# Transformer layer with three attentions and a mixture-of-experts block

A Trainium2 kernel in Tile, and a series of changes to it. Each change is traced through the code, then its result is given.

The kernel computes the attention stages, routes every token to experts, and fetches the routed rows into eight tiles of `acc`, taken in four groups of two. The expert loop then makes sixteen passes of two experts each: one-hot matmuls gather tokens into `X`, matmuls fill `H` in `hps`, the scalar and vector engines form `sg`, and `combine` adds the result to `acc` through `cps`. Expert weights stream through a ring of 16 chunks, and `general()` handles rows beyond the 64 slots per expert inside one runtime `tc.If`, whose contents are scheduled as a unit. `finish` and `last_norm` normalise the rows and scatter them to the output. Tile derives all semaphores from the accesses, and each tag's slots are handed on when the last access to the earlier tile is over.

## The inputs

The reference program's inputs, by name, type and shape:

~~~text
x_prompt: float32 [1, 512, 1024]
x_sample: float32 [8, 8, 1024]
cache_swa_k: float32 [1, 8, 1024, 8, 64]
cache_swa_v: float32 [1, 8, 1024, 8, 64]
state_gla: float32 [1, 8, 4, 64, 128]
cache_mem_k: float32 [1, 8, 256, 4, 256]
cache_mem_v: float32 [1, 8, 256, 4, 256]
mem_prompt: float32 [1, 256, 1024]
g_norm1: float32 [1, 1024]
w_in: float32 [1, 1024, 3088]
w_gk2: float32 [1, 16, 256]
b_gk: float32 [1, 256]
g_gla_out: float32 [1, 128]
w_out: float32 [1, 1024, 1024]
g_norm2: float32 [1, 1024]
g_mem: float32 [1, 1024]
w_cq: float32 [1, 1024, 1024]
w_mk: float32 [1, 1024, 1024]
w_mv: float32 [1, 1024, 1024]
w_co: float32 [1, 1024, 1024]
g_norm3: float32 [1, 1024]
w_gr: float32 [1, 1024, 4]
b_gr: float32 [1, 4]
w_er: float32 [1, 1024, 32]
b_er: float32 [1, 32]
w_e1: float32 [1, 32, 1024, 512]
w_e3: float32 [1, 32, 1024, 512]
w_e2: float32 [1, 32, 512, 1024]
g_final: float32 [1024]
~~~

## The kernel

This version passes the check below. Parts that the changes do not touch are left out, as marked.

~~~python
import math
from contextlib import ExitStack
from itertools import chain
import numpy as np
import concourse.bass as bass
import concourse.tile as tile
from concourse import mybir
from concourse._compat import with_exitstack
F32 = mybir.dt.float32
F32R = mybir.dt.float32r
BF16 = mybir.dt.bfloat16
U8 = mybir.dt.uint8
I32 = mybir.dt.int32
AF = mybir.ActivationFunctionType
OP = mybir.AluOpType
AX = mybir.AxisListType
PSUM = bass.MemoryType.PSUM
T = 576
NP_ = 512
D = 1024
KT = 8
NEG = -1.0e30
EPS = 1e-6
CHUNK_A, CHUNK_B = 11, 5
PAY = 24
LATE = 3
CUT = 128
KV = 4
OC = 2
CKV = 5
PTB = 1
QKL = ((1, 3, 5), (1, 3, 5))
HPS = 2
WST = 3
PB = 4
PTD = 4
DEP = 4
PLAN = ['. x x x x x x x', 'VW x . x x x . x', 'V W . x x x . x', 'V W . x x . . .', 'V']
LEVELS = (32, 16, 8, 4, 2, 1)
SLOPES = [2.0 ** (-8.0 * (h + 1) / 8) for h in range(8)]
KEEP = [j for j in range(512) if j % 16 < 8] + list(range(512, 1024))
def _ln_count(d):
    d = np.asarray(d)
    c = ((d >= 0) & (d <= 128)).astype(np.float64)
    c += (d >= 0) & (d <= 512) & (d % 4 == 0)
    c += (d >= 0) & (d <= 2048) & (d % 16 == 0)
    return np.where(c > 0, np.log(np.maximum(c, 1)), NEG)
# ... lines 48 to 92 left out
    def feat(m):
        return ca(m.T.reshape(KT, 128, m.shape[0]).transpose(1, 0, 2))
    def stat(w):
        n = w.shape[1] // 128
        return ca(w.reshape(KT, 128, n, 128).transpose(2, 1, 0, 3))
    def mov(w):
        n = w.shape[1] // 256
        return ca(w.reshape(2, 4, 128, n, 256).transpose(3, 0, 2, 1, 4))
# ... lines 101 to 138 left out
OUTS = {
# ... lines 140 to 154 left out
def body(ctx: ExitStack, tc: tile.TileContext, I, O, dbg=None):
    nc = tc.nc
    pe, ve, ac, gp, sy = nc.tensor, nc.vector, nc.scalar, nc.gpsimd, nc.sync
    def pool(stack, name, bufs=1, side=None, **kw):
        if side is not None:
            kw["side"] = side
        return stack.enter_context(tc.tile_pool(name=name, bufs=bufs, **kw))
    ac.preload_act_table_set("natural_log_exp_and_others")
    const = pool(ctx, "const")
    gmoe = const.tile([128, 2, 8], F32, name="gmoe")
    ident = const.tile([128, 128], F32, name="ident")
    cs2 = const.tile([128, 145], F32, name="cs2")
    iota, ids, base, tiles8 = cs2[:, 0:128], cs2[:, 128:133], cs2[:, 133:137], cs2[:, 137:145]
    def rsqrt(out, in_, n):
        ac.activation(out, in_, AF.Ln, bias=eps[0:out.shape[0], 0:1], scale=1.0 / n)
        return ac.activation(out, out, AF.Exp, scale=-0.5)
# ... lines 171 to 174 left out
    def one():
        return sm.tile([128, 512], F32, name="sm")
    def pjt():
        return pj.tile([128, 512], F32, name="pj")
# ... lines 179 to 181 left out
    gcol = rpool.tile([128, 3, 8], F32, name="gcol")
    eps = rpool.tile([128, 1], F32, name="eps")
    ve.memset(eps, EPS)
    cst = rpool.tile([128, C_END], F32, name="cst")
    ones = cst[:, C_ON:C_ON + 128]
    lmask = rpool.tile([128, 512], U8, name="lmask")
    def acts():
        out = []
        for part in ("hi", "lo"):
            t = [hilo.tile([128, 4, T], F32R, name=f"{part}{i}") for i in range(2)]
            out.append([t[k // 4][:, k % 4] for k in range(KT)])
        return out
    def wload(src, shape=(128, 8, 128)):
        w = wpool.tile(list(shape), F32, name="wst", bufs=WST)
        sy.dma_start(w.rearrange("p a b -> p (a b)"), src.rearrange("p a b -> p (a b)"))
        return w
    def wparts(w, cuts=1, space=None):
        hi, lo = ((space or wpool).tile(list(w.shape), F32R, name=name, bufs=2) for name in ("whi", "wlo"))
        n = w.shape[1] // cuts
        for s in (slice(i * n, i * n + n) for i in range(cuts)):
            ac.activation(hi[:, s], w[:, s], AF.Copy)
            ve.tensor_tensor(lo[:, s], w[:, s], hi[:, s].bitcast(F32), op=OP.subtract)
        return hi, lo
    def wsplit(src, shape=(128, 8, 128), space=None):
        return wparts(wload(src, shape), 1, space)
    def split_tile(x, hi, lo, g=None):
        if g is None:
            ins = ac.activation(hi, x, AF.Copy)
            ve.tensor_tensor(lo, x, hi.bitcast(F32), op=OP.subtract)
        else:
            ins = ac.activation(hi, x, AF.Copy, scale=g)
            ve.scalar_tensor_tensor(lo, x, g, hi.bitcast(F32), op0=OP.mult, op1=OP.subtract)
        return ins
    def sumsq(acc, x, k, s):
        if k == 0:
            ac.activation(acc, x, AF.Square)
        else:
            ac.activation(s, x, AF.Square)
            ve.tensor_tensor(acc, acc, s, op=OP.add)
    def norm_cols(acc, n, R, new):
        for c0 in range(0, n, 288):
            c1 = min(n, c0 + 288)
            p = new()[:, 0:c1 - c0]
            pe.matmul(p, lhsT=ones, rhs=acc[:, c0:c1], start=True, stop=True)
            rsqrt(R[:, c0:c1], p, D)
    def norm_rows(acc, n, R, new):
        nt = -(-n // 128)
        p = new()
        for i in range(nt):
            m = min(128, n - i * 128)
            pe.matmul(p[0:m, i:i + 1], lhsT=acc[:, i * 128:i * 128 + m], rhs=ones[:, 0:1], start=True, stop=True,
                      skip_group_check=True)
        for a, b, m in ((0, n // 128, 128), (n // 128, nt, n % 128)):
            if b > a:
                rsqrt(R[0:m, a:b], p[0:m, a:b], D)
    def proj_stat_steps(w, xhi, xlo, n, evac):
        for c0 in range(0, n, 288):
            c = slice(c0, min(n, c0 + 288))
            p = pjt()[:, 0:c.stop - c0]
            for k in range(KT):
                for s, (a, b) in enumerate(((w[0], xhi), (w[0], xlo), (w[1], xhi))):
                    pe.matmul(p, lhsT=a[:, k], rhs=b[k][:, c], start=(k == 0 and s == 0), stop=(k == KT - 1 and s == 2))
            if evac:
                evac(c, p)
            yield c, p
    def proj_stat(*a):
        return list(proj_stat_steps(*a))
    def proj_mov_steps(blocks, xhi, xlo, n, evac):
        nt = -(-n // 128)
        for cc, src in enumerate(blocks):
            w = src.shape[-1]
            if w > 256:
                outs = [one()[:, 0:w] for _ in range(nt)]
            else:
                outs = [o[:, c:c + w] for o in [pjt() for _ in range(0, nt, 2)] for c in (0, 256)]
            for kh in range(2):
                whi, wlo = wsplit(src[kh], (128, 4, w), gl if w > 256 else None)
                for i in range(nt):
                    m = min(128, n - i * 128)
                    head, tail = (True, True) if w > 256 else (i % 2 == 0, i % 2 == 1 or i == nt - 1)
                    for k in range(4):
                        xk = kh * 4 + k
                        for s, (a, b) in enumerate(((xhi, whi), (xhi, wlo), (xlo, whi))):
                            pe.matmul(outs[i][0:m], lhsT=a[xk][:, i * 128:i * 128 + m], rhs=b[:, k, :],
                                      start=(kh == 0 and k == 0 and s == 0 and head),
                                      stop=(kh == 1 and k == 3 and s == 2 and tail), skip_group_check=True)
                if kh == 0:
                    yield
# ... lines 270 to 273 left out
    def proj_mov(*a):
        for _ in proj_mov_steps(*a):
            pass
    R1 = rpool.tile([128, T], F32, name="R1")
    R1t = rpool.tile([128, 5], F32, name="R1t")
    xhi, xlo = acts()
    with ExitStack() as st:
        xp = pool(st, "xp", side="right")
        xT = xp.tile([128, KT, T], F32, name="xT")
        w01, w01hi, w01lo = (xp.tile([128, 2, KT, 128], t, name=name) for name, t in (
            ("w01", F32), ("w01hi", F32R), ("w01lo", F32R)))
        cols = [slice(0, 288), slice(288, T)]
        pieces = {0: slice(0, 1), 1: slice(1, 2), 2: slice(2, 4), 4: slice(4, 6), 6: slice(6, 8)}
        for k in range(KT):
            s = pieces.get(k)
# ... lines 289 to 292 left out
            if k == 0:
                sy.dma_start(gcol, I["gcol"][:, 0:3])
                sy.dma_start(xT[:, k, cols[1]], I["xT"][:, k, cols[1]])
            else:
                sy.dma_start(xT[:, k], I["xT"][:, k])
        w2 = wload(I["w_qka"][2])
# ... lines 299 to 302 left out
        lm = xp.tile([128, 512], F32, name="lm")
        sy.dma_start(lm, I["lmask"])
        i_lm = gp.tensor_copy(lmask, lm)
        acc = xp.tile([128, T], F32, name="acc")
        qp = [[(c, one()[:, 0:288]) for c in cols] for n in range(2)]
        for k in range(KT):
            s = pieces.get(k)
            if s:
                ac.activation(w01hi[:, :, s], w01[:, :, s], AF.Copy)
                ve.tensor_tensor(w01lo[:, :, s], w01[:, :, s], w01hi[:, :, s].bitcast(F32), op=OP.subtract)
            for c in cols if k == 0 else [slice(0, T)]:
                if (k, c.start) == (0, 0):
                    ve.tensor_scalar(xhi[k][:, c], xT[:, k, c], gcol[:, 0, k:k + 1], None, op0=OP.mult)
                    ve.scalar_tensor_tensor(xlo[k][:, c], xT[:, k, c], gcol[:, 0, k:k + 1], xhi[k][:, c].bitcast(F32),
                                            op0=OP.mult, op1=OP.subtract)
                else:
                    split_tile(xT[:, k, c], xhi[k][:, c], xlo[k][:, c], gcol[:, 0, k:k + 1])
            for s, (a, b) in enumerate(((w01hi, xhi), (w01hi, xlo), (w01lo, xhi))):
                for n in range(2):
                    for c, p in qp[n]:
                        pe.matmul(p, lhsT=a[:, n, k], rhs=b[k][:, c], start=(k == 0 and s == 0),
                                  stop=(k == KT - 1 and s == 2))
        qp.append(proj_stat(wparts(w2), xhi, xlo, T, None))
        for k in range(KT):
            sumsq(acc, xT[:, k], k, xp.tile([128, T], F32, name="sqt", bufs=2))
# ... lines 328 to 332 left out
    qbT = kvb.tile([128, 4, T], F32, name="qbT")
    kbT = kvb.tile([128, 4, T], F32, name="kbT")
    vb = kvb.tile([128, 5, 512], F32, name="vb")
    oap = pool(kst, "oap")
    oaT = oap.tile([128, 4, T], F32, name="oaT")
    gst = ExitStack()
    gl = pool(gst, "gla", side="right")
    qkaT = gl.tile([128, 4, T], F32, name="qkaT")
    va = gl.tile([128, 5, 512], F32, name="va")
    gT = gl.tile([128, 4, T], F32, name="gT")
    lrT = gl.tile([17, T], F32, name="lrT")
    wgk = gl.tile([17, 256], F32, name="wgk")
    ggla = gl.tile([128, 1], F32, name="ggla")
    lrt = gl.tile([128, 5, 16], F32, name="lrt")
    s0 = gl.tile([128, 2, 8, 128], F32, name="s0")
    wr = rpool.tile([128, KT, 36], F32, name="wr")
    br = rpool.tile([128, 36], F32, name="br")
# ... lines 350 to 362 left out
    def ev_va(cc, i, m, p):
        ac.activation(va[0:m, i, cc * 256:cc * 256 + 256], p[:, 0:256], AF.Copy, scale=R1t[0:m, i:i + 1])
        if cc == 0:
            ve.tensor_scalar(lrt[0:m, i], p[:, 256:272], R1t[0:m, i:i + 1], None, op0=OP.mult)
    def ev_gT(n):
        def ev(c, p):
            g = gT[:, n, c]
            ve.tensor_tensor(g, p, R1[:, c], op=OP.mult)
            u = gl.tile([128, 288], F32, name="su", bufs=2)
            ac.activation(u, g, AF.Exp, scale=-1.0)
            ac.activation(u, u, AF.Ln, bias=ones[:, 0:1])
            ac.activation(u, u, AF.Exp, scale=-1.0)
            ve.scalar_tensor_tensor(g, g, ggla[:, 0:1], u, op0=OP.mult, op1=OP.mult)
        return ev
    def ev_qkb(n):
        if n < 4:
            return lambda c, p: ve.scalar_tensor_tensor(qbT[:, n, c], p, -0.125, R1[:, c], op0=OP.mult, op1=OP.mult)
        return lambda c, p: ve.tensor_tensor(kbT[:, n - 4, c], p, R1[:, c], op=OP.mult)
    def queries_keys():
        for n in (0, 4, 1, 5, 2, 6, 3, 7):
            yield from proj_stat_steps(wsplit(I["w_qkb"][n]), xhi, xlo, T, ev_qkb(n))
    def run(steps):
        for _ in steps:
            pass
    qk_steps = queries_keys()
    def gla_gates():
        la = gl.tile([128, 5, 256], F32, name="la", tag="lat")
# ... lines 390 to 396 left out
        for i in range(5):
# ... lines 398 to 400 left out
            u = gl.tile([128, 288], F32, name="su", bufs=2)[0:m, 0:256]
# ... lines 402 to 416 left out
    bT = gl.tile([128, 2, T], F32, name="bT")
    ql = [gl.tile([128, T], F32, name=f"ql{i}") for i in range(2)]
    kl = [gl.tile([128, T], F32, name=f"kl{i}") for i in range(2)]
    qz = gl.tile([128, 576], F32, name="qz")
# ... lines 421 to 424 left out
    def gla(hp):
        q, k, b = qkaT[:, hp], qkaT[:, 2 + hp], bT[:, hp]
        vcol = [slice((2 * hp + hh) * 128, (2 * hp + hh + 1) * 128) for hh in range(2)]
        kp = gl.tile([128, T], F32, name="kp")
# ... lines 429 to 434 left out
        eb = gl.tile([128, T], F32, name="eb")
        ac.activation(eb, b, AF.Exp)
        qe = gl.tile([128, T], F32, name="qe")
        ve.tensor_tensor(qe, eb, q, op=OP.mult)
        kt = gl.tile([128, 5, 128], F32, name="kt")
# ... lines 440 to 452 left out
        S = gl.tile([128, 9, 128], F32, name="S")
# ... lines 454 to 458 left out
        at = gl.tile([128, 2, 5, 128], F32, name="at", tag="lat")
        gp.memset(at, 0.0)
        for l, s in enumerate(LEVELS):
            W = 512 if s >= 8 else T
            d = gl.tile([128, T], F32, name="dl", bufs=2)
# ... lines 464 to 533 left out
        km = gl.tile([64, 8, 128], F32, name="km")
        gp.tensor_tensor(km, kt[0:64, 4, None, :].to_broadcast([64, 8, 128]),
                         cst[0:64, C_RM8:C_RM8 + 8, None].to_broadcast([64, 8, 128]), op=OP.mult)
        sn = gl.tile([128, 8, 128], F32, name="sn")
# ... lines 538 to 548 left out
    def gla_norm(src, nt):
        x = src[:, 0:nt * 128].rearrange("p (i c) -> p i c", c=128)
        o = gl.tile([128, 4, 128], F32, name="onrm", bufs=2)[:, 0:nt]
        ss = gl.tile([128, 4], F32, name="oss", bufs=2)[:, 0:nt]
# ... lines 553 to 573 left out
    mkT = mempool.tile([128, 8, 256], F32, name="mkT")
    mv = mempool.tile([128, 2, D], F32, name="mv")
# ... lines 576 to 578 left out
    pbias = dl.tile([128, 2, 512], F32, name="pbias")
    sbias = dl.tile([128, 1024], F32, name="sbias")
    qs_ = dl.tile([128, 4, 8, 32], F32, name="qs_")
    sy.dma_start(pbias, I["pbias"])
    gp.dma_start(sbias, I["sbias"])
    def dps_(tag, bufs):
        return dps.tile([128, 512], F32, name="dps_" + tag, bufs=bufs)
    def dil_parts(hp):
        if hp % 2:
            a, b = hilo.tile([128, 3, 512], F32R, name="hi0"), hilo.tile([128, 2, 512], F32R, name="lo0")
        else:
            a, b = dl.tile([128, 3, 512], F32R, name="qp"), dl.tile([128, 2, 512], F32R, name="kp")
# ... lines 591 to 600 left out
    def dil_weights(hp, i, hh, bh, parts):
        L = (i + 1) * 128
# ... lines 603 to 609 left out
        P = dl.tile([128, 512], F32, name="P", bufs=PB)[:, :L]
        mx = dl.tile([128, 3], F32, name="mx", bufs=6)
# ... lines 612 to 618 left out
        pT = dl.tile([128, 512], F32, name="pT", bufs=PTD)[:, :L]
        ac.activation(pT, tp, AF.Copy)
        return pT
    def dil_values(hp, i, hh, pT, ov):
        h = 2 * hp + hh
        for j in range(i + 1):
            pe.matmul(ov[rows[hh], i * 128:i * 128 + 128], lhsT=vb[:, j, h * 64:h * 64 + 64],
                      rhs=pT[:, j * 128:j * 128 + 128], start=(i == 0), stop=(i == 3 and j == 3), skip_group_check=True)
    def dil_bias(hp):
        out = []
        for hh in range(2):
            bh = dl.tile([128, 512], F32, name=f"bh{hh}")
            ve.scalar_tensor_tensor(bh, pbias[:, 0], SLOPES[2 * hp + hh], pbias[:, 1], op0=OP.mult, op1=OP.subtract)
            out.append(bh)
        return out
# ... lines 634 to 646 left out
    def first_steps():
        for c in range(2):
            yield from proj_mov_steps([I["w_vb"][c]], xhi, xlo, T, lambda _, i, m, p: ac.activation(
                vb[0:m, i, c * 256:c * 256 + 256], p, AF.Copy, scale=R1t[0:m, i:i + 1]))
# ... lines 651 to 659 left out
    def cache_tile(shape):
        return dl.tile(shape, F32, name="kv", bufs=KV)
    def dil_sample_weights(pr):
# ... lines 663 to 674 left out
        P = dl.tile([128, 832], F32, name="Ps")
        mx = dl.tile([128, 8], F32, name="mxs", bufs=2)
# ... lines 677 to 684 left out
        pT = dl.tile([128, 7, 128], F32, name="pTs")
# ... lines 686 to 696 left out
    def dil_sample_values(pr, pT, mx):
# ... lines 698 to 712 left out
        oc = dl.tile([128, 128], F32, name="oc", bufs=OC)
# ... lines 714 to 722 left out
    Rm = rpool.tile([128, T], F32, name="R1")[:, 0:256]
    Rmt = mp.tile([128, 2], F32, name="Rmt")
    mparts = []
    def parts_steps():
        mparts.extend(hilo.tile([128, KT, 256], F32R, name=n) for n in ("hi1", "lo1"))
        hi, lo = mparts
        acc = mp.tile([128, 256], F32, name="macc")
        for k in range(KT):
# ... lines 731 to 734 left out
            sumsq(acc, x, k, mp.tile([128, 256], F32, name="sqt"))
# ... lines 736 to 740 left out
    def memory_steps():
        hi, lo = ([t[:, k] for k in range(KT)] for t in mparts)
        for n in range(8):
            proj_stat(wsplit(I["w_mk"][n]), hi, lo, 256, lambda c, p: ve.tensor_tensor(mkT[:, n], p, Rm, op=OP.mult))
            yield
        yield from proj_mov_steps([I["w_mv"][i] for i in range(4)], hi, lo, 256, lambda cc, i, m, p: ve.tensor_scalar(
            mv[0:m, i, cc * 256:cc * 256 + 256], p, Rmt[0:m, i:i + 1], None, op0=OP.mult))
    steps = chain(first_steps(), parts_steps(), memory_steps())
    weights = []
    def do(what):
        for c in what:
            if c == "W":
                weights.append((len(weights), *dil_sample_weights(len(weights))))
            elif c == "V":
                dil_sample_values(*next(turn))
            elif c == "x":
                next(steps, None)
            yield
# ... lines 759 to 781 left out
    hT = hpool.tile([128, KT, T], F32, name="hT")
# ... lines 783 to 786 left out
    R2 = rpool.tile([128, T], F32, name="R1")
    q2 = cp.tile([128, 2, T], F32, name="q2")
    acc2 = q2[:, 0]
    h1hi, h1lo = (cp.tile([128, KT, T], F32R, name=name) for name in ("h1hi", "h1lo"))
    h1hi, h1lo = ([t[:, k] for k in range(KT)] for t in (h1hi, h1lo))
    mkhi, mklo = (cp.tile([128, 8, 256], F32R, name=name) for name in ("mkhi", "mklo"))
    mvhi, mvlo = (cp.tile([128, 2, D], F32R, name=name) for name in ("mvhi", "mvlo"))
    qz2 = cp.tile([128, 2, 2, 8, 32], F32, name="qz2")
# ... lines 795 to 809 left out
    def soft(P, s, n):
        mx = cb.tile([128, 8], F32, name="cmx", bufs=6)
        ve.tensor_reduce(mx[:, 0:n], s, axis=AX.X, op=OP.max, negate=True)
        for i in range(n):
            ac.activation(P[:, i], s[:, i], AF.Exp, bias=mx[:, i:i + 1], accum_out=mx[:, 2 + i:3 + i])
        ve.reciprocal(mx[:, 4:4 + n], mx[:, 2:2 + n])
        return mx[:, 4:4 + n]
    def products(a, b):
        (ahi, alo), (bhi, blo) = a, b
        return (ahi, bhi), (alo, bhi), (ahi, blo)
    def cross_scores(h, q2):
        qs = [cb.tile([128, 2, 512], F32R, name=name) for name in ("q2hi", "q2lo")]
# ... lines 822 to 834 left out
    def cross_values(h, scores):
        pT = [cb.tile([128, 2, 512], F32R, name=name, bufs=PTB) for name in ("cphi", "cplo")]
        for ip in range(2):
            P = cb.tile([128, 2, 256], F32, name="cP", bufs=2)
# ... lines 839 to 854 left out
    def cross_sample(h):
        s = one().rearrange("p (a b) -> p a b", a=2)[:, 0:1]
        for g, dh in ((0, 0), (0, 1), (1, 0), (1, 1)):
            mk = cb.tile([128, 4, 256], F32, name="ckv", bufs=CKV)
# ... lines 859 to 862 left out
        P = cb.tile([128, 1, 256], F32, name="cPs")
        rs = soft(P, s, 1)
        rm = cb.tile([128, 2], F32, name="crm", bufs=2)
        ve.tensor_scalar(rm, cst[:, C_BB4:C_BB4 + 2], rs, None, op0=OP.mult)
        pT = cb.tile([128, 256], F32, name="cpTs")
# ... lines 868 to 872 left out
        for g, kt in ((0, 0), (0, 1), (1, 0), (1, 1)):
            mvt = cb.tile([128, 4, 256], F32, name="ckv", bufs=CKV)
            sy.dma_start(mvt, I["mvc"][h, g, kt])
            for c in range(4):
                pe.matmul(ov[quads[c], g * 256:g * 256 + 256], lhsT=pT[:, kt * 128 + c * 32:kt * 128 + c * 32 + 32],
                          rhs=mvt[:, c], start=(kt == 0 and g == 0), stop=(kt == 1 and g == 1), skip_group_check=True)
        oc = cb.tile([128, 256], F32, name="coc")
        ve.tensor_scalar(oc, ov[:, 0:256], rm[:, 0:1], None, op0=OP.mult)
# ... lines 881 to 890 left out
    for h in range(4):
        q2 = cp.tile([128, 2, T], F32, name="q2")
# ... lines 893 to 903 left out
    acc = keep.tile([128, 8, D], F32, name="acc")
    pay = keep.tile([128, 8, PAY], F32, name="pay")
    payt = keep.tile([128, 5, PAY], F32, name="payt")
    place = keep.tile([128, 5, 1], F32, name="place")
    src = keep.tile([128, 8], I32, name="src")
    dst = keep.tile([128, 8], I32, name="dst")
    more = keep.tile([128, 40], I32, name="more")
    wpa = pool(ctx, "experts_a", side="right")
    rows_d = pool(ctx, "rows_d", space=bass.MemoryType.DRAM).tile([T, D], F32, name="rows_d")
    halves = [(i, slice(0, 128), slice(i * 128, i * 128 + 128)) for i in range(4)] + [(4, r, slice(512, T)) for r in rows]
    def row_indices(t, ids, scratch):
        f = scratch(2)
        ve.tensor_scalar(f[:, 0:1], ids, -1.0, 0.0, op0=OP.add, op1=OP.max)
        ve.tensor_copy(src[:, t:t + 1], f[:, 0:1])
        ve.tensor_scalar(f[:, 1:2], ids, 0.0, 8192.0, op0=OP.is_equal, op1=OP.mult)
        ve.scalar_tensor_tensor(f[:, 1:2], ids, -1.0, f[:, 1:2], op0=OP.add, op1=OP.add)
        ve.tensor_copy(dst[:, t:t + 1], f[:, 1:2])
    def fetch_rows(out, index):
        return gp.indirect_dma_start(out=out, out_offset=None, in_=rows_d[:, :],
                                     in_offset=bass.IndirectOffsetOnAxis(ap=index, axis=0))
    def place_hot(out, at):
        ve.tensor_tensor(out, iota[:, None].to_broadcast([128, 5, 128]), at.to_broadcast([128, 5, 128]), op=OP.is_equal)
    def by_place(ps, hot, x):
        for i in range(5):
            r = slice(0, 128 if i < 4 else 64)
            pe.matmul(ps, lhsT=hot[r, i], rhs=x[r, i], start=(i == 0), stop=(i == 4), skip_group_check=True)
    with ExitStack() as st:
        rp = pool(st, "route")
        acc3, last = acc[:, 5, 0:T], acc[:, 6, 0:T]
        hots = [acc[:, 5 + t % 3, 0:640].rearrange("p (i c) -> p i c", c=128) for t in (2, 0, 1, 2, 0, 1, 2, 0)]
        R3t = rp.tile([128, 5], F32, name="R3t")
        flags = rp.tile([128, 2, 128], BF16, name="flags")
        gp.tensor_copy(flags.rearrange("p a b -> p (a b)"), cst[:, C_ST:C_ON + 128])
        L = rp.tile([128, 5, 36], F32, name="L")
        lg = one()
        def logits(n):
            for i, r, t in halves:
                pe.matmul(lg[r, i * 36:i * 36 + 36], lhsT=hT[:, n, t], rhs=wr[:, n], start=(n == 0 and i == 0),
                          stop=(n == KT - 1 and i == 4), skip_group_check=True)
        def tokens(n):
            cs = slice(n * 128, n * 128 + 128)
            tp = one()
            for i in range(4):
                pe.transpose(tp[:, i * 128:i * 128 + 128], hT[:, n, i * 128:i * 128 + 128], ident)
            ac.activation(acc[:, 0:4, cs], tp.rearrange("p (i c) -> p i c", c=128), AF.Copy)
            if n in (3, 7):
                tp = one()
                for m in range(4):
                    pe.transpose(tp[0:64, m * 128:m * 128 + 128], hT[:, n - 3 + m, 512:T], ident)
                ac.activation(acc[0:64, 4, (n - 3) * 128:(n + 1) * 128], tp[0:64], AF.Copy)
            for at, c in {3: ((4, slice(0, 512)), (0, slice(0, 512))), 6: ((0, slice(512, 896)),),
                          7: ((4, slice(512, D)), (0, slice(896, D)))}.get(n, ()):
                if at:
                    ac.dma_start(rows_d[512:T, c], acc[0:64, 4, c])
                else:
                    ac.dma_start(rows_d[0:512, c].rearrange("(i p) c -> p i c", p=128), acc[:, 0:4, c])
        for n in range(KT - 1):
            proj_stat(wsplit(I["w_co"][n]), ohi, olo, T,
# ... lines 962 to 967 left out
        def rowsum(x, start):
            for i, r, t in halves:
                ins = pe.matmul(rs3[r, i:i + 1], lhsT=x[:, t], rhs=ones[:, 0:1], start=(start and i == 0),
                                stop=(not start and i == 4), skip_group_check=True)
            return ins
        def ev_last(c, p):
            ve.tensor_tensor(hT[:, KT - 1, c], hT[:, KT - 1, c], p, op=OP.add)
            ac.activation(last[:, c], hT[:, KT - 1, c], AF.Square)
            if c.start == 0:
                rowsum(acc3, True)
# ... lines 978 to 985 left out
        def rt(*shape):
            _n[0] += 1
            return rp.tile([128] + list(shape), F32, name=f"rt{_n[0]}")
# ... lines 989 to 992 left out
        def first_max(x, w):
            m, t, tm = rt(5, 1), rt(5, w), rt(5, 1)
            b = [128, 5, w]
            ve.tensor_reduce(m, x, axis=AX.X, op=OP.max)
            ve.tensor_tensor(t, x, m.to_broadcast(b), op=OP.is_equal)
            ve.tensor_tensor(t, t, rev[:, None, 0:w].to_broadcast(b), op=OP.mult)
            ve.tensor_reduce(tm, t, axis=AX.X, op=OP.max)
            return m, t, tm.to_broadcast(b)
# ... lines 1001 to 1017 left out
        best = rp.tile([128, 5, 4], BF16, name="best")
# ... lines 1019 to 1031 left out
        ve.tensor_copy(src[:, 0:2], f)
        i_first = [fetch_rows(acc[:, t], src[:, t:t + 1]) for t in range(2)][-1]
        other, sel, sel1, sel2, oh1, oh2, oh12 = rt(5, 4), rt(5, 4, 8), *(rt(5, 8) for _ in range(5))
        ve.tensor_tensor(other, tg, tgm, op=OP.is_lt)
# ... lines 1036 to 1045 left out
        M = rp.tile([128, 5, 32], BF16, name="M")
# ... lines 1047 to 1080 left out
        def payload(ts):
            ps = one()
            for t in ts:
                if t >= 2:
                    place_hot(hots[t], at8[:, :, t:t + 1])
                by_place(ps[:, t * PAY:(t + 1) * PAY], hots[t], payt)
            ve.tensor_copy(pay[:, ts[0]:ts[-1] + 1], ps[:, ts[0] * PAY:(ts[-1] + 1) * PAY].rearrange("p (t c) -> p t c", c=PAY))
        payload([0, 1])
        payload([2, 3, 4, 5, 6, 7])
        for t in range(8):
            row_indices(t, pay[:, t, 20:21], rt)
            if t >= 2:
                fetch_rows(acc[:, t], src[:, t:t + 1])
        tc.keep_in_program_order(ac.preload_act_table_set("silu_and_others"))
    ps1.close()
    ws = ctx.enter_context(ExitStack())
    wpb = pool(ws, "experts_b", reuse_waits="tile")
    mw = pool(ws, "moe", reuse_waits="tile")
    xps = pool(ws, "xps", bufs=3, space=PSUM)
    hps = pool(ws, "hps", bufs=HPS, space=PSUM)
    cps = pool(ws, "cps", bufs=5 - HPS, space=PSUM)
    def xp_():
        return xps.tile([128, 512], F32, name="xp")
    def cp_():
        return cps.tile([128, 512], F32, name="cp")
    def tokens_x():
        return mw.tile([128, KT, 256], F32, name="X", bufs=2)
    def hp_():
        return hps.tile([128, 512], F32, name="hp")
    HOMES = [(wpa, f"wa{i}") for i in range(CHUNK_A)] + [
        (wpb, f"wb{i}") for i in range(CHUNK_B)]
    RING = len(HOMES)
    ring, views = [], {}
    def wchunk():
        home, tag = HOMES[len(ring) % RING]
        ring.append(home.tile([128, 2048], F32, name=f"wc{len(ring)}", tag=tag))
        return ring[-1]
    def load_one(p, n):
        w = wchunk()
        if n < 8:
# ... lines 1121 to 1123 left out
            views[p, "in", q, h] = lambda k2, c: w[:, k2, c * 512:c * 512 + 512]
        elif p < 15:
            c, h = divmod(n - 8, 2)
            sy.dma_start(w, I["w2"][2 * p + h, c])
            w = w.rearrange("p (j c) -> p j c", j=4)
            views[p, "out", c, h] = lambda j: w[:, j]
        else:
            c = n - 8
            w = w.rearrange("p (h j c) -> p h j c", h=2, j=4)
# ... lines 1133 to 1137 left out
    def loads_to(n):
        for i in range(len(ring), min(n, 192)):
            load_one(*divmod(i, 12))
    loads_to(RING)
    gf = mw.tile([128, D], F32, name="gf")
    gp.dma_start(gf, I["g_fin"].to_broadcast([128, D]))
    def store_rows(x, index):
        gp.indirect_dma_start(out=O["y"][:, :], out_offset=bass.IndirectOffsetOnAxis(ap=index, axis=0), in_=x, in_offset=None,
                              bounds_check=T - 1, oob_is_err=False)
    def finish(tiles):
        n = len(tiles)
        s = mw.tile([128, 2, 2], F32, name="ss")
        r = mw.tile([128, 2], F32, name="sr")[:, 0:n]
        for i, (a, _) in enumerate(tiles):
            for c in range(2):
                sq = mw.tile([128, 512], F32, name="sq")
                ac.activation(sq, a[:, c * 512:c * 512 + 512], AF.Square, scale=D ** -0.5, accum_out=s[:, i, c:c + 1])
        ve.scalar_tensor_tensor(r, s[:, 0:n, 0], EPS, s[:, 0:n, 1], op0=OP.add, op1=OP.add)
        ac.activation(r, r, AF.Ln)
        ac.activation(r, r, AF.Exp, scale=-0.5)
        for i, (a, index) in enumerate(tiles):
            ve.scalar_tensor_tensor(a, a, r[:, i:i + 1], gf, op0=OP.mult, op1=OP.mult)
            store_rows(a, index)
    def features(rows_, Xe):
        for b in range(2):
            ps = xp_()
            for k in range(4):
                pe.transpose(ps[:, k * 128:k * 128 + 128], rows_[:, (4 * b + k) * 128:(4 * b + k + 1) * 128], ident)
            for k in range(4):
                ve.tensor_scalar(Xe[:, 4 * b + k], ps[:, k * 128:k * 128 + 128], gmoe[:, 0, 4 * b + k:4 * b + k + 1], None,
                                 op0=OP.mult)
    def dense(Xe, sv, e, add):
        def piece(x):
            w = mw.tile([128, 512], F32, name="piece", tag="sq")
            gp.dma_start(w, x.rearrange("e p c -> p (e c)"))
            return w
        H = [hp_(), hp_()]
        for k in range(KT):
            for c in range(2):
                at = k % 2 * 1024 + c * 512
                pe.matmul(H[c], lhsT=Xe[:, k], rhs=piece(I["w13"][bass.ds(e, 1), k // 2][:, :, at:at + 512]), start=(k == 0),
                          stop=(k == KT - 1))
        sg = mw.tile([128, 512], F32, name="sg")
        ac.activation(sg, H[0], AF.Silu, scale=sv[:, 0:1])
        ve.scalar_tensor_tensor(sg, H[1], sv[:, 1:2], sg, op0=OP.mult, op1=OP.mult)
        ps = xp_()
        for j in range(4):
            pe.transpose(ps[:, j * 128:j * 128 + 128], sg[:, j * 128:j * 128 + 128], ident)
        ac.activation(sg, ps, AF.Copy)
        for c in range(2):
            Y = hp_()
            for j in range(4):
                pe.matmul(Y, lhsT=sg[:, j * 128:j * 128 + 128],
                          rhs=piece(I["w2"][bass.ds(e, 1), c][:, :, j * 512:j * 512 + 512]), start=(j == 0), stop=(j == 3))
            add(slice(c * 512, c * 512 + 512), Y)
    def general():
        total = nc.values_load(more[0:1, 36:37], min_val=0, max_val=64)
        with tc.If(total > 0):
            for t in range(8):
                with tc.For_i(0, 8) as j:
                    n_e = nc.values_load(more[0:1, bass.ds(j + t // 2 * 8, 1)], min_val=0, max_val=1)
                    with tc.For_i(0, n_e):
                        X0, Xe = tokens_x(), tokens_x()[:, :, 0:128]
                        rows_ = X0[:, 0:4].rearrange("p a b -> p (a b)")
                        fetch_rows(rows_, src[:, t:t + 1])
                        features(rows_, Xe)
                        sv, late = (mw.tile([128, w], F32, name=n, bufs=2) for n, w in (("sv", 2), ("late", 8)))
                        ve.tensor_scalar(late, pay[:, t, 0:8], 64.0, None, op0=OP.is_gt)
                        gates = pay[:, t, 8:20].rearrange("p (j c) -> p j c", c=3)
                        ve.tensor_tensor(late.rearrange("p (j c) -> p j c", c=2), late.rearrange("p (j c) -> p j c", c=2),
                                         gates[:, :, 1:3], op=OP.mult)
                        ve.tensor_copy(sv[:, 0:1], pay[:, t, 8:9])
                        ve.tensor_copy(sv[:, 1:2], late[:, bass.ds(j, 1)])
                        dense(Xe, sv, j + t // 2 * 8, lambda cs, Y: ve.tensor_tensor(acc[:, t, cs], acc[:, t, cs], Y, op=OP.add))
            at = mw.tile([128, 1], F32, name="at")
            px = mw.tile([128, PAY], F32, name="px")
            g8 = mw.tile([128, 8], F32, name="g8")
            ix = mw.tile([128, 2], I32, name="ix")
            for g in range(4):
                ve.memset(at, 640.0 * g + 256)
                n_g = nc.values_load(more[0:1, 32 + g:33 + g], min_val=0, max_val=3)
                with tc.For_i(0, n_g):
                    X0, Xe = tokens_x(), tokens_x()[:, :, 0:128]
                    flat = X0.rearrange("p a b -> p (a b)")
                    rows_, hot = flat[:, 0:D], flat[:, D:D + 640].rearrange("p (i c) -> p i c", c=128)
                    pl = mw.tile([128, 5, 1], F32, name="pl")
                    ve.tensor_tensor(pl, place, at[:, None, :].to_broadcast([128, 5, 1]), op=OP.subtract)
                    place_hot(hot, pl)
                    ps = xp_()
                    by_place(ps[:, 0:PAY], hot, payt)
                    ve.tensor_copy(px, ps[:, 0:PAY])
                    f = mw.tile([128, 2], F32, name="ixf")
                    id_ = px[:, 20:21]
                    ve.tensor_scalar(f[:, 0:1], id_, -1.0, 0.0, op0=OP.add, op1=OP.max)
                    ve.tensor_scalar(f[:, 1:2], id_, 0.0, 8192.0, op0=OP.is_equal, op1=OP.mult)
                    ve.scalar_tensor_tensor(f[:, 1:2], id_, -1.0, f[:, 1:2], op0=OP.add, op1=OP.add)
                    ve.tensor_copy(ix, f)
                    ve.tensor_copy(g8.rearrange("p (j c) -> p j c", c=2),
                                   px[:, 8:20].rearrange("p (j c) -> p j c", c=3)[:, :, 1:3])
                    fetch_rows(rows_, ix[:, 0:1])
                    features(rows_, Xe)
                    ax = mw.tile([128, D], F32, name="ax", tag="yhi")
                    ve.tensor_copy(ax, rows_)
                    with tc.For_i(0, 8) as j:
                        sv = mw.tile([128, 2], F32, name="sv", bufs=2)
                        ve.tensor_copy(sv[:, 0:1], px[:, 8:9])
                        ve.tensor_copy(sv[:, 1:2], g8[:, bass.ds(j, 1)])
                        dense(Xe, sv, j + 8 * g, lambda cs, Y: ve.tensor_tensor(ax[:, cs], ax[:, cs], Y, op=OP.add))
                    finish([(ax, ix[:, 1:2])])
                    ve.tensor_scalar(at, at, 128.0, None, op0=OP.add)
    general()
    parts = {}
    def split_group(g):
        pt = [mw.tile([128, 2, D], F32R, name=n) for n in ("pthi", "ptlo")]
        for b in range(4):
            cs = slice(b * 256, b * 256 + 256)
            split_tile(acc[:, 2 * g:2 * g + 2, cs], pt[0][:, :, cs], pt[1][:, :, cs])
        parts[g] = pt
    def slots_of(q):
        oh = mw.tile([128, 2, 256], F32R, name="oh", bufs=2)
        for c in range(2):
            ve.tensor_tensor(oh[:, c].rearrange("p (e s) -> p e s", e=4), iota[:, None, 0:64].to_broadcast([128, 4, 64]),
                             pay[:, q // 2 * 2 + c, q % 2 * 4:q % 2 * 4 + 4, None].to_broadcast([128, 4, 64]), op=OP.is_equal)
        return oh
    def gather(q, oh, X, banks):
        pt = parts[q // 2]
        for b in banks:
            ps = xp_()
            for k in range(2):
                kk = 2 * b + k
                for c in range(2):
                    for s in range(2):
                        pe.matmul(ps[:, k * 256:k * 256 + 256], lhsT=pt[s][:, c, kk * 128:kk * 128 + 128], rhs=oh[:, c],
                                  start=(k + c + s == 0), stop=(k + c + s == 3), skip_group_check=True)
            for k in range(2):
                kk = 2 * b + k
                g3 = gmoe[:, 0, kk:kk + 1]
                if b % 2:
                    ac.activation(X[:, kk], ps[:, k * 256:k * 256 + 256], AF.Copy, scale=g3)
                else:
                    ve.tensor_scalar(X[:, kk], ps[:, k * 256:k * 256 + 256], g3, None, op0=OP.mult)
    def scales(p, oh):
        oT = mw.tile([128, 256], F32R, name="oT", bufs=2)
        sv = mw.tile([128, 2], F32, name="sv", bufs=2)
        at = slice(p % 2 * 128, p % 2 * 128 + 128)
        ps = xp_()
        for c in range(2):
            t = p // 4 * 2 + c
            pe.matmul(ps[:, 256:259], lhsT=oh[:, c, at].bitcast(F32), rhs=pay[:, t, 8 + p % 4 * 3:11 + p % 4 * 3],
                      start=(c == 0), stop=(c == 1), skip_group_check=True)
        for c in range(2):
            pe.transpose(ps[:, c * 128:c * 128 + 128], oh[:, c, at].bitcast(F32), ident)
        ac.activation(oT, ps[:, 0:256], AF.Copy)
        for e in range(2):
            ve.tensor_copy(sv[rows[e]], ps[rows[e], 256:258 + e:1 + e])
        return sv, oT
    def combine(y, oT, p, cs, after=None):
        for c in range(2):
            ps = cp_()[:, 0:cs.stop - cs.start]
            for s in range(2):
                pe.matmul(ps, lhsT=oT[:, c * 128:c * 128 + 128], rhs=y[s][:, cs], start=(s == 0), stop=(s == 1))
            a = acc[:, p // 4 * 2 + c, cs]
            ve.tensor_tensor(a, a, ps, op=OP.add)
            if after:
                after(c, cs)
    tail_s = mw.tile([128, 8], F32, name="tail_s").rearrange("p (i c) -> p i c", c=4)
    def last_norm(c, cs):
        a, s = acc[:, 6 + c], tail_s[:, c]
        sq = mw.tile([128, 512], F32, name="sq")[:, 0:cs.stop - cs.start]
        part = {0: 0, 512: 1, 768: 2}[cs.start]
        ac.activation(sq, a[:, cs], AF.Square, scale=D ** -0.5, accum_out=s[:, part:part + 1])
        if part == 0:
            gp.tensor_tensor(a[:, cs], a[:, cs], gf[:, cs], op=OP.mult)
        elif part == 1:
            ve.scalar_tensor_tensor(s[:, 3:4], s[:, 0:1], EPS, s[:, 1:2], op0=OP.add, op1=OP.add)
        else:
            r = s[:, 2:3]
            ac.activation(r, r, AF.Ln, bias=s[:, 3:4])
# ... lines 1316 to 1318 left out
            ve.scalar_tensor_tensor(a[:, 512:], a[:, 512:], r, gf[:, 512:D], op0=OP.mult, op1=OP.mult)
            store_rows(a, dst[:, 6 + c:7 + c])
    split_group(0)
    oh, X = slots_of(0), tokens_x()
    so, done, nxt = None, None, None
    for p in range(16):
        if p == 0:
            gather(0, oh, X, range(4))
        if p % 2 == 0 and p < 14:
            nxt = slots_of(p // 2 + 1), tokens_x()
        so = scales(p, oh)
        H = [hp_(), hp_()]
        at = p % 2 * 128
        for k in range(KT):
            for c in range(2):
                for e in range(2):
                    i_h = pe.matmul(H[c][rows[e]], lhsT=X[:, k, at + e * 64:at + e * 64 + 64],
                                    rhs=views[p, "in", k // 2, e](k % 2, c), start=(k == 0), stop=(k == KT - 1))
        sv, oT = so
        with tc.issue_after(i_h.ins):
            if done:
                combine(*done, slice(0, 512))
            if p < 14:
                if p % 4 == 2:
                    split_group(p // 4 + 1)
                gather(p // 2 + 1, *nxt, range(2) if p % 2 == 0 else range(2, 4))
        sg = mw.tile([128, 512], F32, name="sg")
        ac.activation(sg, H[0], AF.Silu, scale=sv[:, 0:1])
        if p == 15:
            tc.keep_in_program_order(ac.preload_act_table_set("natural_log_exp_and_others"))
        ve.scalar_tensor_tensor(sg, H[1], sv[:, 1:2], sg, op0=OP.mult, op1=OP.mult)
        ps = xp_()
        for j in range(4):
            pe.transpose(ps[:, j * 128:j * 128 + 128], sg[:, j * 128:j * 128 + 128], ident)
        if done:
            combine(*done, slice(512, D))
            if p % 4 == 0:
                finish([(acc[:, t], dst[:, t:t + 1]) for t in (p // 2 - 2, p // 2 - 1)])
        hT_ = sg.rearrange("p (a b) -> p a b", a=4)
        ac.activation(sg, ps, AF.Copy)
        y = [mw.tile([128, D], F32R, name=name) for name in ("yhi", "ylo")]
        n = 4 if p == 15 else 2
        w = D // n
        for c in range(n):
            cs = slice(c * w, c * w + w)
            Y = hp_()[:, 0:w]
            for j in range(4):
                for e in range(2):
                    i_y = pe.matmul(Y[rows[e]], lhsT=hT_[:, j, rows[e]], rhs=views[p, "out", c, e](j), start=(j == 0),
                                    stop=(j == 3))
            split_tile(Y, *(z[:, cs] for z in y))
            if p == 15 and c % 2:
                with tc.issue_after(i_y.ins):
                    for z in [slice(0, 512)] if c == 1 else [slice(512, 768), slice(768, D)]:
                        combine(y, oT, p, z, last_norm)
        done = y, oT, p
        if p % 2 and nxt:
            (oh, X), nxt = nxt, None
        loads_to(12 * (p + 1) + RING)
def kernel(**inputs):
# ... lines 1379 to 1382 left out
    I = {n: nc.dram_tensor(n, a.shape, mybir.dt.from_np(a.dtype), kind="ExternalInput").ap() for n, a in arrays.items()}
    O = {n: nc.dram_tensor("o_" + n, s, F32, kind="ExternalOutput").ap() for n, s in OUTS.items()}
# ... lines 1385 to 1389 left out
~~~

## The check

Each version is built for the chip and then run in the instruction-level simulator with its race detector on. The run must end, and the outputs must be finite and agree with the reference within bounds. A version can fail by a data race (a PSUM bank conflict among them), a semaphore race, a deadlock, NaN or inf, wrong values, a read of memory that it has not written, or a refusal by the build. The simulator fills memory that was never written with NaN and refuses most reads of bytes that still belong to an earlier tile. Tile gives a tile its slot at its first write; tiles of one tag take their slots in the order in which the code first writes them, while other ready work may be reordered; a deadlock over slots is found when the kernel is built.

## Change 1, to the kernel above

~~~diff
--- before.py
+++ after.py
@@ -23,6 +23,7 @@
 EPS = 1e-6
 CHUNK_A, CHUNK_B = 11, 5
 PAY = 24
+GENERAL = 11
 LATE = 3
 CUT = 128
 KV = 4
@@ -1171,7 +1172,7 @@
             w = mw.tile([128, 512], F32, name="piece", tag="sq")
             gp.dma_start(w, x.rearrange("e p c -> p (e c)"))
             return w
-        H = [hp_(), hp_()]
+        H = [cp_(), cp_()]
         for k in range(KT):
             for c in range(2):
                 at = k % 2 * 1024 + c * 512
@@ -1185,7 +1186,7 @@
             pe.transpose(ps[:, j * 128:j * 128 + 128], sg[:, j * 128:j * 128 + 128], ident)
         ac.activation(sg, ps, AF.Copy)
         for c in range(2):
-            Y = hp_()
+            Y = cp_()
             for j in range(4):
                 pe.matmul(Y, lhsT=sg[:, j * 128:j * 128 + 128],
                           rhs=piece(I["w2"][bass.ds(e, 1), c][:, :, j * 512:j * 512 + 512]), start=(j == 0), stop=(j == 3))
@@ -1201,7 +1202,7 @@
                         rows_ = X0[:, 0:4].rearrange("p a b -> p (a b)")
                         fetch_rows(rows_, src[:, t:t + 1])
                         features(rows_, Xe)
-                        sv, late = (mw.tile([128, w], F32, name=n, bufs=2) for n, w in (("sv", 2), ("late", 8)))
+                        sv, late = (mw.tile([128, w], F32, name=n) for n, w in (("gsv", 2), ("late", 8)))
                         ve.tensor_scalar(late, pay[:, t, 0:8], 64.0, None, op0=OP.is_gt)
                         gates = pay[:, t, 8:20].rearrange("p (j c) -> p j c", c=3)
                         ve.tensor_tensor(late.rearrange("p (j c) -> p j c", c=2), late.rearrange("p (j c) -> p j c", c=2),
@@ -1239,13 +1240,12 @@
                     ax = mw.tile([128, D], F32, name="ax", tag="yhi")
                     ve.tensor_copy(ax, rows_)
                     with tc.For_i(0, 8) as j:
-                        sv = mw.tile([128, 2], F32, name="sv", bufs=2)
+                        sv = mw.tile([128, 2], F32, name="gsv")
                         ve.tensor_copy(sv[:, 0:1], px[:, 8:9])
                         ve.tensor_copy(sv[:, 1:2], g8[:, bass.ds(j, 1)])
                         dense(Xe, sv, j + 8 * g, lambda cs, Y: ve.tensor_tensor(ax[:, cs], ax[:, cs], Y, op=OP.add))
                     finish([(ax, ix[:, 1:2])])
                     ve.tensor_scalar(at, at, 128.0, None, op0=OP.add)
-    general()
     parts = {}
     def split_group(g):
         pt = [mw.tile([128, 2, D], F32R, name=n) for n in ("pthi", "ptlo")]
@@ -1292,6 +1292,9 @@
             ve.tensor_copy(sv[rows[e]], ps[rows[e], 256:258 + e:1 + e])
         return sv, oT
     def combine(y, oT, p, cs, after=None):
+        if cs.stop - cs.start > 512:
+            combine(y, oT, p, slice(0, 512))
+            return combine(y, oT, p, slice(512, D))
         for c in range(2):
             ps = cp_()[:, 0:cs.stop - cs.start]
             for s in range(2):
@@ -1324,7 +1327,7 @@
     for p in range(16):
         if p == 0:
             gather(0, oh, X, range(4))
-        if p % 2 == 0 and p < 14:
+        if p % 2 == 0 and p < 14 and p != GENERAL - 1:
             nxt = slots_of(p // 2 + 1), tokens_x()
         so = scales(p, oh)
         H = [hp_(), hp_()]
@@ -1337,10 +1340,14 @@
         sv, oT = so
         with tc.issue_after(i_h.ins):
             if done:
-                combine(*done, slice(0, 512))
-            if p < 14:
-                if p % 4 == 2:
-                    split_group(p // 4 + 1)
+                combine(*done, slice(0, D if p == GENERAL else 512))
+            if p % 4 == 2 and p < 14:
+                split_group(p // 4 + 1)
+            if p == GENERAL:
+                general()
+                nxt = slots_of(p // 2 + 1), tokens_x()
+                gather(p // 2 + 1, *nxt, range(4))
+            elif nxt:
                 gather(p // 2 + 1, *nxt, range(2) if p % 2 == 0 else range(2, 4))
         sg = mw.tile([128, 512], F32, name="sg")
         ac.activation(sg, H[0], AF.Silu, scale=sv[:, 0:1])
@@ -1350,10 +1357,11 @@
         ps = xp_()
         for j in range(4):
             pe.transpose(ps[:, j * 128:j * 128 + 128], sg[:, j * 128:j * 128 + 128], ident)
-        if done:
+        if done and p != GENERAL:
             combine(*done, slice(512, D))
-            if p % 4 == 0:
-                finish([(acc[:, t], dst[:, t:t + 1]) for t in (p // 2 - 2, p // 2 - 1)])
+        if p > GENERAL and p < 15:
+            g = p - GENERAL - 1
+            finish([(acc[:, t], dst[:, t:t + 1]) for t in (2 * g, 2 * g + 1)])
         hT_ = sg.rearrange("p (a b) -> p a b", a=4)
         ac.activation(sg, ps, AF.Copy)
         y = [mw.tile([128, D], F32R, name=name) for name in ("yhi", "ylo")]
~~~

This moves `general()` into pass `p == GENERAL` of the expert loop, gives `dense` its `H` and `Y` from `cps` and its scales from `gsv`, and postpones `finish` and one `gather`. Two things are to be checked: whether every tile `general()` writes gets a slot without needing one that `H`, `sv` or `oT` still holds, and whether each `acc` group is split before and stored after `general()` adds to it.

In pass 11 `H` keeps both `hps` slots across `general()`, and `sv` and `oT` keep one slot each; the body of `general()` names none of these three tags. `dense` puts its `H` in two of the three `cps` slots and `Y` in the third, and the second `Y` reuses a bank that `sg` has read. The `combine` just before has width `D`, so it runs both halves and leaves `cps` and `yhi`, the tag of `ax`, free. Pass 10 skips `tokens_x()` and the matmuls into `H` read `X` last, so both `X` slots are free. `scales` has copied its `xps` bank out. The `sg` slot was last read by the `Y` matmuls of pass 10, and the other tags of the body hold no live tile. Every tile finds a slot.

`split_group` reads group 0 before the loop and groups 1, 2 and 3 in passes 2, 6 and 10. `general()` adds to `acc` in pass 11. `finish` stores groups 0, 1 and 2 in passes 12, 13 and 14; pass 11's `combine`, the last into group 2, falls in pass 12. `last_norm` stores group 3 in pass 15. Each group is split before and stored after the additions.

Verdict: it passes the check.

Result: the version passed the check.

## Change 2, on top of change 1

~~~diff
--- before.py
+++ after.py
@@ -1186,7 +1186,7 @@
             pe.transpose(ps[:, j * 128:j * 128 + 128], sg[:, j * 128:j * 128 + 128], ident)
         ac.activation(sg, ps, AF.Copy)
         for c in range(2):
-            Y = cp_()
+            Y = hp_()
             for j in range(4):
                 pe.matmul(Y, lhsT=sg[:, j * 128:j * 128 + 128],
                           rhs=piece(I["w2"][bass.ds(e, 1), c][:, :, j * 512:j * 512 + 512]), start=(j == 0), stop=(j == 3))
~~~

This takes the output tile `Y` in `dense` from `hps` instead of `cps`, while `H` in `dense` stays in `cps`. Two things are to be checked: whether `hps` has a slot for `Y` that does not depend on reads of the loop's `H` coming after `general()`, and whether the loop's `H[0]` and `H[1]` keep their sums until `AF.Silu` and the multiply read them.

`HPS = 2`, and `H = [hp_(), hp_()]` of pass 11 fills both slots of `hps` before `general()` is reached. `H[0]` is released by `ac.activation(sg, H[0], AF.Silu, scale=sv[:, 0:1])` and `H[1]` by the multiply after it. Both write the loop's `sg`, a tag with one slot. `dense` is traced 12 times inside `general()` and writes an `sg` each time, and code order puts those 12 tiles before the loop's. The readers of `H` therefore cannot move ahead of the `tc.If(total > 0)` block.

That block is one scheduling unit, and `Y = hp_()` inside it needs a slot where 0 of 2 are free. The block waits for the loop's `H` to be released, the release waits for the loop's `sg`, and that `sg` waits for the block. The circle is closed.

The sums themselves are safe: a held slot is not handed on, so nothing overwrites the two banks before their readers. It is this holding that starves `Y`, and the build ends in a deadlock.

Verdict: it deadlocks.

Result: the version deadlocked.

~~~text
DeadlockException: Deadlock detected!
Tile hp_8626 (needed by I-8499, BassTileConditionalBlock from kernel.py::1196) is waiting for a slot of tag 'hp' (without tag= or offset=, a tile's tag is its name) of pool 'hps' (bufs=2); all of that tag's slots are held by hp_8435, hp_8436.
Tile wc156_10569 (needed by I-10570, InstDMACopy from kernel.py::1123) is waiting for a slot of tag 'wb1' of pool 'experts_b' (bufs=1); all of that tag's slots are held by wc140_8409.
Tile wc157_10571 (needed by I-10572, InstDMACopy from kernel.py::1123) is waiting for a slot of tag 'wb2' of pool 'experts_b' (bufs=1); all of that tag's slots are held by wc141_8411.
Tile wc158_10573 (needed by I-10574, InstDMACopy from kernel.py::1123) is waiting for a slot of tag 'wb3' of pool 'experts_b' (bufs=1); all of that tag's slots are held by wc142_8413.
[cut]
~~~

## Change 3, on top of change 1

~~~diff
--- before.py
+++ after.py
@@ -1240,7 +1240,7 @@
                     ax = mw.tile([128, D], F32, name="ax", tag="yhi")
                     ve.tensor_copy(ax, rows_)
                     with tc.For_i(0, 8) as j:
-                        sv = mw.tile([128, 2], F32, name="gsv")
+                        sv = mw.tile([128, 2], F32, name="sv", bufs=2)
                         ve.tensor_copy(sv[:, 0:1], px[:, 8:9])
                         ve.tensor_copy(sv[:, 1:2], g8[:, bass.ds(j, 1)])
                         dense(Xe, sv, j + 8 * g, lambda cs, Y: ve.tensor_tensor(ax[:, cs], ax[:, cs], Y, op=OP.add))
~~~

This gives the scale tile of the `For_i(0, 8)` loop under `range(4)` in `general()` the tag `sv` with two slots instead of `gsv`. Two things are to be checked: whether each such tile finds an `sv` slot other than the one the expert loop's `sv` holds across `general()`, and whether that held `sv` keeps the values from `scales` until its last read.

`scales` makes `sv` with `bufs=2`. Pass 11's tile is written before `general()` and read after it, by `AF.Silu` as `sv[:, 0:1]` and by the multiply as `sv[:, 1:2]`; so 1 slot is held and 1 is free. `for g in range(4)` traces four bodies, and each now makes an `sv` of the same tag. Four tiles share a tag of two slots, so the body counts as using both.

The `tc.If(total > 0)` block is scheduled as one unit and needs the slots its body uses to be free when it starts: 2 needed, 1 free. The held slot comes back only after `AF.Silu` and the multiply. These write the loop's `sg`, whose single slot goes first, in code order, to the `sg` tiles of `dense` inside the block. The block waits for `sv`, `sv` for the loop's `sg`, and that `sg` for the block.

The values from `scales` do survive, since no other tile gets the held slot. The second place holds, yet the build cannot order the work and deadlocks.

Verdict: it deadlocks.

Result: the version deadlocked.

~~~text
DeadlockException: Deadlock detected!
Tile sv_9816 (needed by I-8499, BassTileConditionalBlock from kernel.py::1196) is waiting for a slot of tag 'sv' (without tag= or offset=, a tile's tag is its name) of pool 'moe' (bufs=2); only 1 of that tag's slots is held (by sv_8426), but this control-flow block can't start until as many are free as its body uses.
Tile wc156_10569 (needed by I-10570, InstDMACopy from kernel.py::1123) is waiting for a slot of tag 'wb1' of pool 'experts_b' (bufs=1); all of that tag's slots are held by wc140_8409.
Tile wc157_10571 (needed by I-10572, InstDMACopy from kernel.py::1123) is waiting for a slot of tag 'wb2' of pool 'experts_b' (bufs=1); all of that tag's slots are held by wc141_8411.
[cut]
~~~

## Change 4, on top of change 1

~~~diff
--- before.py
+++ after.py
@@ -1202,7 +1202,7 @@
                         rows_ = X0[:, 0:4].rearrange("p a b -> p (a b)")
                         fetch_rows(rows_, src[:, t:t + 1])
                         features(rows_, Xe)
-                        sv, late = (mw.tile([128, w], F32, name=n) for n, w in (("gsv", 2), ("late", 8)))
+                        sv, late = (mw.tile([128, w], F32, name=n, bufs=2) for n, w in (("sv", 2), ("late", 8)))
                         ve.tensor_scalar(late, pay[:, t, 0:8], 64.0, None, op0=OP.is_gt)
                         gates = pay[:, t, 8:20].rearrange("p (j c) -> p j c", c=3)
                         ve.tensor_tensor(late.rearrange("p (j c) -> p j c", c=2), late.rearrange("p (j c) -> p j c", c=2),
~~~

This gives the scale tile in the `range(8)` part of `general()` the tag `sv` instead of `gsv`, and gives `sv` and `late` two slots each there. Two things are to be checked: whether all eight traced bodies can place `sv` without the slot that the expert loop's `sv` holds, and whether that held `sv` still contains the values from `scales` when read after `general()`.

`for t in range(8)` in `general()` is unrolled, so eight bodies are traced, each with one tile of tag `sv` and `bufs=2`. They share a tag of two slots, so the block counts as using both. Outside, `so = scales(p, oh)` of pass 11 has already written an `sv`, and its reads, `scale=sv[:, 0:1]` in `AF.Silu` and `sv[:, 1:2]` in the multiply, stand after `general()`. That leaves 1 free slot. All eight bodies sit under one `tc.If(total > 0)`, a single scheduling unit that starts only when both slots its body uses are free.

Running the two reads first would release the slot, but both instructions write the loop's `sg`. That tag has one slot, and the `sg` tiles of `dense` precede it in code order, inside the block. So the block waits for the held `sv`, that `sv` waits for the loop's `sg`, and that `sg` waits for the block: a deadlock.

`late` adds no obstacle, as only `general()` names it and both of its slots are free. The held `sv` also keeps its values, because its slot is never given away.

Verdict: it deadlocks.

Result: the version deadlocked.

~~~text
DeadlockException: Deadlock detected!
Tile sv_8561 (needed by I-8499, BassTileConditionalBlock from kernel.py::1196) is waiting for a slot of tag 'sv' (without tag= or offset=, a tile's tag is its name) of pool 'moe' (bufs=2); only 1 of that tag's slots is held (by sv_8426), but this control-flow block can't start until as many are free as its body uses.
Tile wc156_10569 (needed by I-10570, InstDMACopy from kernel.py::1123) is waiting for a slot of tag 'wb1' of pool 'experts_b' (bufs=1); all of that tag's slots are held by wc140_8409.
Tile wc157_10571 (needed by I-10572, InstDMACopy from kernel.py::1123) is waiting for a slot of tag 'wb2' of pool 'experts_b' (bufs=1); all of that tag's slots are held by wc141_8411.
[cut]
~~~

## Change 5, on top of change 1

~~~diff
--- before.py
+++ after.py
@@ -1172,7 +1172,7 @@
             w = mw.tile([128, 512], F32, name="piece", tag="sq")
             gp.dma_start(w, x.rearrange("e p c -> p (e c)"))
             return w
-        H = [cp_(), cp_()]
+        H = [hp_(), hp_()]
         for k in range(KT):
             for c in range(2):
                 at = k % 2 * 1024 + c * 512
@@ -1186,7 +1186,7 @@
             pe.transpose(ps[:, j * 128:j * 128 + 128], sg[:, j * 128:j * 128 + 128], ident)
         ac.activation(sg, ps, AF.Copy)
         for c in range(2):
-            Y = cp_()
+            Y = hp_()
             for j in range(4):
                 pe.matmul(Y, lhsT=sg[:, j * 128:j * 128 + 128],
                           rhs=piece(I["w2"][bass.ds(e, 1), c][:, :, j * 512:j * 512 + 512]), start=(j == 0), stop=(j == 3))
~~~

This takes all the matmul output tiles of `dense`, the pair `H` and each `Y`, from `hps` instead of `cps`. Two things are to be checked: whether `hps`, with `HPS` slots, can place the `H` pair of `dense` before the expert loop's `H` is read after `general()`, and whether each `Y` can take a slot once `sg` has consumed the `H` of `dense`.

`hps` has `HPS = 2` slots, and the loop's `H = [hp_(), hp_()]` in pass 11 occupies both when `general()` is traced. The pair in `dense` is now `H = [hp_(), hp_()]` too, so the `tc.If(total > 0)` block asks for two slots with 0 free. The loop's `H[0]` is last read by `AF.Silu` and `H[1]` by the multiply, both after `general()`. These instructions write `sg`, a tag with one slot, and the `sg` tiles of `dense` come earlier in code order, inside the block. So the reads cannot be pulled forward.

The circle is then complete: the first `H` of `dense` waits for a slot of `hps`, that slot for the loop's `AF.Silu`, this for the loop's `sg`, and that `sg` for the block containing the waiting `H`.

Within `dense`, `AF.Silu` and the multiply finish with both `H` banks before `Y` is first written, so each of the two `Y` tiles would find a returned slot. That place is sound by itself, but the block never starts and the build deadlocks.

Verdict: it deadlocks.

Result: the version deadlocked.

~~~text
DeadlockException: Deadlock detected!
Tile hp_8567 (needed by I-8499, BassTileConditionalBlock from kernel.py::1196) is waiting for a slot of tag 'hp' (without tag= or offset=, a tile's tag is its name) of pool 'hps' (bufs=2); all of that tag's slots are held by hp_8435, hp_8436.
Tile wc156_10569 (needed by I-10570, InstDMACopy from kernel.py::1123) is waiting for a slot of tag 'wb1' of pool 'experts_b' (bufs=1); all of that tag's slots are held by wc140_8409.
Tile wc157_10571 (needed by I-10572, InstDMACopy from kernel.py::1123) is waiting for a slot of tag 'wb2' of pool 'experts_b' (bufs=1); all of that tag's slots are held by wc141_8411.
Tile wc158_10573 (needed by I-10574, InstDMACopy from kernel.py::1123) is waiting for a slot of tag 'wb3' of pool 'experts_b' (bufs=1); all of that tag's slots are held by wc142_8413.
[cut]
~~~
